# A change to a kernel

A Trainium2 kernel in Tile. Each change is traced through the code before it is run; then its result is given, and at the end why.

## The inputs

From the reference program:

~~~python
D_MODEL = 1024
BATCH = 1
SEQ = 1024
DEPTH = 1
N_MIXERS = 2
EPS = 1e-6
ATT_Q_HEADS = 16
ATT_KV_HEADS = 4
ATT_GROUP = ATT_Q_HEADS // ATT_KV_HEADS
ATT_HEAD_DIM = 64
WINDOW = 128
ATT_BLOCK = 128
REL_BUCKETS = 32
REL_MAX_DIST = 128
RET_HEADS = 4
RET_QK_DIM = D_MODEL // RET_HEADS
RET_V_DIM = 2 * RET_QK_DIM
RET_CHUNK = 128
ROPE_BASE = 10000.0
FFN_HIDDEN = -(-8 * D_MODEL // (3 * 256)) * 256
CHUNK = 64
N_MOD = 6
M_HEADS = 4
M_QK_DIM = 128
M_V_DIM = 256
M_QK_WIDTH = M_HEADS * M_QK_DIM
M_V_WIDTH = M_HEADS * M_V_DIM
CONV_WIDTH = 4
A_HEADS = 8
Q_LORA = 384
KV_LORA = 256
QK_NOPE = 128
QK_ROPE = 64
V_HEAD = 128
A_V_WIDTH = A_HEADS * V_HEAD
ROPE_THETA = 10000.0
Q_BLOCK = 128
N_BRANCHES = 2
IN_SIZES = (M_QK_WIDTH, M_QK_WIDTH, M_V_WIDTH, M_V_WIDTH, M_HEADS, M_HEADS,
            Q_LORA, KV_LORA, QK_ROPE, N_BRANCHES * D_MODEL)
D_IN = sum(IN_SIZES)
IN_SPLIT_POINTS = tuple(sum(IN_SIZES[:i + 1]) for i in range(len(IN_SIZES) - 1))
N_GROUPS = 4
def setup_inputs(seed=0):
    out = dict(first_inputs(seed))
    for name, value in second_inputs(seed + 1).items():
        if name != "x":
            out[name + "_2"] = value
    return out
def setup_inputs(seed=0):
    import zlib
    import numpy as np
    out = dict(_drawn_inputs(seed))
    spreads = {}
    factors = {'att_sink': 64.0,
     'mix_norm_pre': 3.931,
     'mix_norm_post': 2.864,
     'ffn_norm_pre': 2.675,
     'ffn_norm_post': 3.423,
     'mod_b_2': 3.458,
     'norm1_g_2': 8.0,
     'conv_b_2': 8.0,
     'igate_b_2': 64.0,
     'fgate_b_2': 7.545,
     'q_norm_g_2': 8.0,
     'kv_norm_g_2': 8.0,
     'w_uq_2': 3.751,
     'norm2_g_2': 5.39,
     'b_group_2': 7.762,
     'b_router_2': 8.0,
     'final_norm_g_2': 7.517}
    for name, (base, spread) in spreads.items():
        noise = np.random.default_rng([zlib.crc32(name.encode()), seed]).standard_normal(out[name].shape)
        drawn = base * np.exp(spread * noise) if base else spread * noise
        out[name] = __import__('jax').numpy.asarray(drawn.astype(out[name].dtype))
    for name, factor in factors.items():
        out[name] = (out[name] * factor).astype(out[name].dtype)
    return out
~~~

## The kernel

This version passes the check below. Parts that the changes do not touch are left out, as marked.

~~~python
import math
from contextlib import ExitStack
import numpy as np
import concourse.bass as bass
import concourse.tile as tile
from concourse import mybir
from concourse._compat import with_exitstack
F32 = mybir.dt.float32
F32R = mybir.dt.float32r
I32 = mybir.dt.int32
AF = mybir.ActivationFunctionType
OP = mybir.AluOpType
# ... lines 13 to 15 left out
D = 1024
# ... lines 17 to 22 left out
def row_bcast(src, n, parts=128, offset=0):
    return bass.AP(tensor=src.tensor, offset=src.offset + offset, ap=[[0, parts], [1, n]])
class Kernel:
    def __init__(self, ctx, tc, a):
        self.ctx, self.tc, self.nc, self.a = ctx, tc, tc.nc, a
    def consts(self):
        nc, a = self.nc, self.a
        self.const = self.ctx.enter_context(self.tc.tile_pool(name="const", bufs=1))
# ... lines 31 to 35 left out
        self.dram = self.ctx.enter_context(self.tc.tile_pool(name="dram", bufs=1, space=DRAM))
    def pools(self):
        tc, ctx = self.tc, self.ctx
        self.big = ctx.enter_context(tc.tile_pool(name="big", bufs=1))
        self.TL = self.region(3, "TL", F32R)
        self.Y = self.region(1, "Y")
        self.small = ctx.enter_context(tc.tile_pool(name="small", bufs=3))
        self.wp = ctx.enter_context(tc.tile_pool(name="wp", bufs=1))
        self.raw_bufs, self.hl_bufs = 3, 3
        self.k2p = ctx.enter_context(tc.tile_pool(name="k2p", bufs=1))
        self.ps = ctx.enter_context(tc.tile_pool(name="ps", bufs=1, space=PSUM))
    def k4(self, shape, name, dt=F32):
        return self.arena.tile(shape, dt, name=name, tag="k4", bufs=self.k4_bufs)
    def junk(self):
        return self.k2p.tile([128, D], mybir.dt.bfloat16, name="junk", tag="k2", bufs=4)
    def k3(self, shape, name, dt=F32):
        return self.arena.tile(shape, dt, name=name, tag="k3", bufs=8)
    def k2(self, shape, name, dt=F32):
        return self.k2p.tile(shape, dt, name=name, tag="k2", bufs=4)
    def h2(self, shape, name, dt=F32):
        return self.arena.tile(shape, dt, name=name, tag="h2", bufs=8)
    def vx(self, shape, name, dt=F32):
        return self.arena.tile(shape, dt, name=name, tag="vx", bufs=4)
    def region(self, r, name, dt=F32):
        return self.big.tile([128, 8, S], dt, name=name, tag=f"R{r}")
    def pmm(self, shape=(128, 512)):
        return self.ps.tile(list(shape), F32, name="mm", tag="mm", bufs=3)
    def ptp(self, shape=(128, 512)):
        return self.ps.tile(list(shape), F32, name="pt", tag="tp", bufs=2)
    def pss(self, shape=(128, 512)):
        return self.ps.tile(list(shape), F32, name="pss", tag="s", bufs=3)
    def pany(self, shape=(128, 512)):
        self.flip = not getattr(self, "flip", False)
        return self.pmm(shape) if self.flip else self.pss(shape)
# ... lines 70 to 93 left out
    def silu_col(self, cvec, name):
        nc = self.nc
        r = self.k2([8, 128], "crow")
        nc.sync.dma_start(r, cvec.rearrange("o (k p) -> (o k) p", p=128))
        ps = self.ptp()
        nc.tensor.transpose(ps[:, 0:8], r, self.ident[0:8, 0:8])
        out = self.const.tile([128, 8], F32, name=name)
        nc.scalar.activation(out, ps[:, 0:8], AF.Silu)
        return out
    def mod_rows(self, w, j, ccol, out, offset):
        nc = self.nc
        ps = self.pss()
        for k in range(8):
            raw = self.k4([128, D], "mraw")
            nc.sync.dma_start(raw, w[0, k * 128:k * 128 + 128, j * D:j * D + D])
# ... lines 109 to 118 left out
    def sumsq(self, src, junk):
        nc = self.nc
        ss = self.sm("ss", 1)
        nc.scalar.activation(junk, src, AF.Square, accum_out=ss)
        return ss
    def split(self, h, l, src, engine=None):
        self.nc.scalar.activation(h, src, AF.Copy)
        (engine or self.nc.vector).tensor_tensor(l, src, f32(h), op=OP.subtract)
# ... lines 127 to 137 left out
    def raw_unit(self, src, shape=(2, 512)):
        nc = self.nc
        raw = self.wp.tile([128, 1024], F32, name="raw", bufs=self.raw_bufs)
        if not isinstance(src, list):
            src = [src]
        n0 = 0
        raw_v = raw if shape is None else raw[:, :shape[0] * shape[1]].rearrange("p (a b) -> p a b", a=shape[0])
        for s in src:
            if len(src) == 1:
                nc.sync.dma_start(raw_v, s)
            else:
                w = s.shape[-1]
                nc.sync.dma_start(raw_v[:, :, n0:n0 + w], s)
                n0 += w
        return raw
    def wunit(self, src, shape=None, k4=False, dst=None, raw=None):
        n = 1024 if shape is None else shape[0] * shape[1]
        raw = (self.raw_unit(src, shape) if raw is None else raw)[:, :n]
        if dst is not None:
# ... lines 157 to 159 left out
        else:
            h = self.wp.tile([128, 1024], F32R, name="wh", bufs=self.hl_bufs)
            l = self.wp.tile([128, 1024], F32R, name="wl", bufs=self.hl_bufs)
        h, l = h[:, :n], l[:, :n]
        self.split(h, l, raw)
        if shape is not None:
# ... lines 166 to 168 left out
    def mm3(self, ps, triples):
        nc = self.nc
        n = len(triples)
        for i, (ah, al, bh, bl) in enumerate(triples):
            nc.tensor.matmul(ps, ah, bh, start=i == 0, stop=False)
            nc.tensor.matmul(ps, ah, bl, start=False, stop=False)
            nc.tensor.matmul(ps, al, bh, start=False, stop=i == n - 1)
    def mm3_steps(self, ps, triples, per):
        nc = self.nc
        n = len(triples)
        for i, (ah, al, bh, bl) in enumerate(triples):
            nc.tensor.matmul(ps, ah, bh, start=i == 0, stop=False)
            nc.tensor.matmul(ps, ah, bl, start=False, stop=False)
            nc.tensor.matmul(ps, al, bh, start=False, stop=i == n - 1)
            if i % per == per - 1 and i < n - 1:
                yield
# ... lines 185 to 195 stand in the diff
                if k == 0:
# ... lines 197 to 202 stand in the diff
                nc.tensor.matmul(ps[32 * q:32 * q + 32, 0:256], self.one[:, 0:32], acc[:, q * 256:(q + 1) * 256],
                                 start=True, stop=True, tile_position=(0, 32 * q))
            def quad(v):
                t = self.k2([128, 256], "quad")
                nc.sync.dma_start(t, bass.AP(tensor=v.tensor, offset=v.offset, ap=[[256, 4], [0, 32], [1, 256]]))
                return t
            t = self.k2([128, 256], "quad")
            nc.vector.tensor_tensor(t, ps[:, 0:256], quad(b[0, j * D:(j + 1) * D]), op=OP.add)
            if g is not None:
                nc.vector.scalar_tensor_tensor(t, t, g[0], quad(a[g[1]]), op0=OP.add, op1=OP.mult)
            d = self.r[name] = self.dram.tile([1, D], F32, name="r" + name)
            nc.sync.dma_start(d.rearrange("o (q n) -> (o q) n", q=4), t[0:128:32, :])
    def load_cols(self, pool, row, name, n=8):
# ... lines 216 to 218 left out
        ps = self.ptp()
# ... lines 220 to 223 left out
    def block1_attention(self):
# ... lines 225 to 228 left out
        with ExitStack() as ctx:
# ... lines 230 to 235 left out
            self.cc = self.silu_col(a["c"], "cc")
# ... lines 237 to 257 left out
            def x_to_T(half):
# ... lines 259 to 261 left out
                r = self.rstd(ss, 4, 1.0 / D)
# ... lines 263 to 265 left out
                for k in range(8):
                    ps = self.pany()
# ... lines 268 to 271 left out
                    if k % 2 == 0:
                        nc.scalar.activation(t, ps, AF.Copy)
# ... lines 274 to 300 left out
            self.mod_rows(ada_w, 1, self.cc, A1, ab[:, 8:16])
# ... lines 302 to 307 left out
            self.mod_rows(ada_w, 0, self.cc, B1, ab[:, 0:8])
# ... lines 309 to 311 left out
            def project(g, kvu, order, QW=None):
                KH, KL = self.k4([128, S], "KH", F32R), self.k4([128, S], "KL", F32R)
                V = self.arena.tile([128, NT, 64], F32, name="V", tag="v", bufs=2)
                Q = [[None] * 4 for _ in range(2)]
                G[g] = (KH, KL, V, Q)
                for u, half in order:
                    s = slice(half * 512, half * 512 + 512)
                    ps = self.pmm()
                    wh, wl = kvu if u is None else QW[u]
                    yield from self.mm3_steps(ps, [(wh[:, k], wl[:, k], TH[:, k, s], TL[:, k, s])
                                                   for k in range(8)], 3)
                    if u is None:
                        nc.scalar.activation(KH[0:64, s], ps[0:64], AF.Copy)
                        nc.scalar.activation(KH[64:128, s], ps[0:64], AF.Copy)
                        VT = self.k2([64, 512], "VT")
                        nc.scalar.activation(VT, ps[64:128], AF.Copy)
                        for p0 in (0, 64):
                            nc.vector.tensor_tensor(KL[p0:p0 + 64, s], ps[0:64], f32(KH[0:64, s]), op=OP.subtract)
                        if QW is None:
                            QW = q_units(g)
# ... lines 332 to 335 left out
                        nc.scalar.activation(V[:, 4 * half:4 * half + 4], pv, AF.Copy)
# ... lines 337 to 339 left out
                    nc.scalar.activation(qa[0:64], ps[0:64], AF.Copy, scale=0.125)
                    nc.scalar.activation(qb[64:128], ps[64:128], AF.Copy, scale=0.125)
# ... lines 342 to 347 left out
            def scores(g, n, bias):
# ... lines 349 to 376 left out
                for h in range(4):
                    if h == 3:
                        nc.scalar.activation(P[h][:, :w], P[h][:, :w], AF.Copy, scale=den[:, h:h + 1])
# ... lines 380 to 382 left out
            def values(g, n, P):
# ... lines 384 to 386 left out
                for kt in range(k0, k1):
# ... lines 388 to 392 left out
                    nc.scalar.activation(PT, ps, AF.Copy)
# ... lines 394 to 396 left out
                nc.scalar.activation(Y[:, n, 256 * g:256 * g + 256].rearrange("p (a b) -> p a b", a=2),
                                     po, AF.Copy)
            G = {}
            self.r, self.suffix = {}, {"ada": "", "mod": "_2"}
            mods = self.mod_steps("ada", self.cc, (("G1", 2, (0.0, "mix_norm_post")), ("A2", 4, (1.0, "ffn_norm_pre")),
# ... lines 402 to 408 left out
            for n in range(12):
                next(proj)
# ... lines 411 to 414 left out
            for n in range(32):
# ... lines 416 to 424 left out
                for _ in range(STEPS[g][n]):
                    next(proj, None)
                next(mods, None)
                values(g, n, P)
                if g == 3:
                    next(first)
                P = Pn
            for _ in mods:
                pass
            self.wo_raw = [self.raw_unit(self.wo_src(1, k)) for k in range(0, 6, 2)]
            for _ in first:
                pass
# ... lines 437 to 440 left out
    def out_proj(self, i, nh, units):
        TH, TL = self.TH, self.TL
        s = slice(i * 128, i * 128 + 128)
        ps = self.pmm()
        self.mm3(ps, [(TH[:, k, s], TL[:, k, s], units[k // 2][0][:, k % 2], units[k // 2][1][:, k % 2])
                      for k in range(8)])
        self.nc.scalar.activation(self.Y[:, i, nh * 512:nh * 512 + 512], ps, AF.Copy)
    def out_proj_first(self):
        units = [self.wo_unit(0, k) for k in range(0, 6, 2)]
        units.append(self.wo_unit(0, 6, [self.k4([128, D], n, F32R) for n in ("uh", "ul")]))
        for i in range(NT):
            s = slice(i * 128, i * 128 + 128)
            self.split(self.TH[:, :, s], self.TL[:, :, s], self.Y[:, i, :].rearrange("p (k q) -> p k q", k=8))
# ... lines 454 to 457 left out
    def residual_norm(self, i, G, A, xin, xout, xt):
# ... lines 459 to 461 left out
        G, A = view(G), view(A)
# ... lines 463 to 466 left out
        r = self.rstd(ss, 1, 1.0 / D)
# ... lines 468 to 471 left out
        r = self.rstd(ss, 1, 1.0 / D)
        nc.vector.scalar_tensor_tensor(Yi, xt, r, A, op0=OP.mult, op1=OP.mult)
        yield
    def xt_slot(self, i, last=False):
# ... lines 476 to 479 left out
        t = self.wp.tile([128, D], F32, name="xt", tag="raw", bufs=self.raw_bufs) if raw else t4([128, D], "xt")
        return t.rearrange("p (a b) -> p a b", a=2)
    def norms(self, make):
        live = []
        for i in range(NT):
            live.append(make(i))
            for t in live[:-4:-1]:
                next(t, None)
            yield
        for t in live[:-3:-1]:
            next(t)
        yield
        next(live[-1])
        yield
    def bcast(self, row, name):
        t = self.vx([128, D], name)
        self.nc.sync.dma_start(t, row_bcast(row, D))
        return t
    def block_sums(self, B):
        nc, V = self.nc, self.nc.vector
        TH, TL, Y = self.TH, self.TL, self.Y
        two = lambda f, n: [f([128, 2, 512], n, F32R) for _ in range(2)]
# ... lines 502 to 505 left out
        self.T = T = {"00": ([TH[:, k, a] for k in range(4)], [TL[:, k, a] for k in range(4)]),
                      "10": ([TH[:, 4 + k, a] for k in range(4)], [TL[:, 4 + k, a] for k in range(4)]),
                      "11": ([TH[:, 4 + k, b] for k in range(4)], [TL[:, 4 + k, b] for k in range(4)]),
                      "t1": ([TH[:, k, b] for k in range(4)], [TL[:, k, b] for k in range(4)]),
# ... lines 510 to 514 left out
        def low(n, k, t):
            self.split(T[n][0][k], T[n][1][k], t)
        for k in range(4):
            B0, B1 = B[:, k:k + 1], B[:, 4 + k:5 + k]
            t1, t3 = self.k2([128, 512], "t1"), self.k2([128, 512], "t3")
            t2, t4 = self.h2([128, 512], "t2"), self.h2([128, 512], "t4")
# ... lines 521 to 523 left out
            V.scalar_tensor_tensor(t1, p01, B0, x00, op0=OP.add, op1=OP.subtract)
            p11, p10 = transposed(self.pany(), 1, 4 + k), transposed(self.pany(), 0, 4 + k)
            h, l = T["11"][0][k], T["11"][1][k]
            nc.scalar.activation(h, p11, AF.Identity, bias=B1)
            V.scalar_tensor_tensor(t2, p11, B1, t1, op0=OP.add, op1=OP.subtract)
            low("t1", k, t1)
# ... lines 530 to 536 left out
    def left_sums(self, raw, w, s):
        V = self.nc.vector
        a0, a1 = raw[0][:, 0:512], raw[0][:, 512:1024]
        b0, b1 = raw[1][:, 0:512], raw[1][:, 512:1024]
        self.split(w[0], w[1], b1)
        V.tensor_tensor(b1, b0, b1, op=OP.add)
        yield
        V.tensor_tensor(b0, a0, b0, op=OP.subtract)
        V.tensor_tensor(a0, b1, a0, op=OP.subtract)
        yield
        self.split(s[2], s[3], raw[1])
        yield
        V.tensor_tensor(a1, a1, a0, op=OP.subtract)
        self.split(s[0], s[1], raw[0])
        yield
    def left_parts(self, w):
        cut = lambda h, l, n: ([h[:, n * 512 + k * 128:n * 512 + k * 128 + 128] for k in range(4)],
                               [l[:, n * 512 + k * 128:n * 512 + k * 128 + 128] for k in range(4)])
        parts = {"a11": cut(w[0], w[1], 0), "a12": cut(w[0], w[1], 1)}
        if len(w) > 2:
            parts.update(a22=cut(w[2], w[3], 0), s2=cut(w[4], w[5], 0), s4=cut(w[4], w[5], 1),
                         s3=cut(w[6], w[7], 0), s1=cut(w[6], w[7], 1))
        return parts
    def product(self, ps, a, b):
        nc = self.nc
        for k in range(4):
            (ah, al), (bh, bl) = (a[0][k], a[1][k]), (b[0][k], b[1][k])
            nc.tensor.matmul(ps, ah, bh, start=k == 0, stop=False)
            nc.tensor.matmul(ps, ah, bl, start=False, stop=False)
            nc.tensor.matmul(ps, al, bh, start=False, stop=k == 3)
    def block1_ffn(self, dbg=None):
        nc, tc, a = self.nc, self.tc, self.a
        V = nc.vector
        TH, TL, Y = self.TH, self.TL, self.Y
        w_in, w_out = a["ffn_w_in"], a["ffn_w_out"]
        NH = 22
        G1, A2 = self.bcast(self.r["G1"], "G1"), self.bcast(self.r["A2"], "A2")
        B2 = self.load_cols(self.const, self.r["B2"], "B2")
        x1 = self.dram.tile([S, D], F32, name="x1")
        units = [self.wo_unit(1, 0, [self.k4([128, D], n, F32R) for n in ("uh", "ul")], self.wo_raw[0]),
                 self.wo_unit(1, 2, [self.k4([128, D], n, F32R) for n in ("uh", "ul")], self.wo_raw[1]),
                 self.wo_unit(1, 4, [self.vx([128, D], n, F32R) for n in ("uh", "ul")], self.wo_raw[2]),
# ... lines 579 to 582 left out
        for i in range(NT):
            self.out_proj(i, 1, units)
            next(norms)
            if i == 6:
                self.half_to_T(0, B2)
        midd = [self.dram.tile([NH, 128, S], F32, name=n) for n in ("midh", "midl")]
        src = lambda j: [w_in[0, :, c:c + 128].rearrange("(k p) m -> p k m", p=128) for c in (j * 128, (NH + j) * 128)]
        W, TT = {}, {}
        def upper(j, raw):
            W[j] = [self.wp.tile([128, 1024], F32R, name=n, bufs=self.hl_bufs) for n in ("wh", "wl")]
            self.split(W[j][0], W[j][1], raw)
        def prep(j, lone):
            raw = [self.raw_unit(u, (8, 128)) for u in src(j)]
            if not lone:
                upper(j, raw[0])
            yield
            W[j] += [self.k2([128, 512], n, F32R) for n in ("a22h", "a22l")] + [SP[:, j % 2 * 4 + n] for n in range(4)]
            yield from self.left_sums(raw, W[j][2:4], W[j][4:])
        def first_two(j):
            A, T = self.left_parts(W[j]), self.T
            TT[j] = t = {}
            ps = self.pany()
            self.product(ps, A["a11"], T["00"])
            t[0] = self.h2([128, 512], "p1")
            nc.scalar.activation(t[0], ps, AF.Copy)
            yield
            ps = self.pany()
            self.product(ps, A["a12"], T["10"])
            t[2] = self.h2([128, 512], "sa")
            V.tensor_tensor(t[2], ps, t[0], op=OP.add)
            nc.scalar.activation(t[2], t[2], AF.Silu)
        def out(j, half, m):
            s = slice(half * 512, half * 512 + 512)
            h, l = self.h2([128, 512], "mh", F32R), self.h2([128, 512], "ml", F32R)
            self.split(h, l, m)
            for d, t in zip(midd, (h, l)):
                nc.sync.dma_start(d[j, :, s], f32(t))
        def pair(j, early):
            A, T = self.left_parts(W[j]), self.T
            for _ in () if early else first_two(j):
                yield
            t = TT[j]
            def add(dst, src, *ab):
                ps = self.pany()
                self.product(ps, A[ab[0]], T[ab[1]])
                V.tensor_tensor(dst, ps, src, op=OP.add)
                return ps
            yield
            add(t[0], t[0], "s2", "t2")
            yield
            t[1], t[3] = self.h2([128, 512], "u4"), self.h2([128, 512], "c22")
            ps = add(t[1], t[0], "s1", "t1")
            yield
            add(t[0], t[0], "s3", "t3")
            V.tensor_tensor(t[3], ps, t[0], op=OP.add)
            yield
            add(t[0], t[0], "a22", "t4")
            V.tensor_tensor(t[0], t[0], t[2], op=OP.mult)
            out(j, 0, t[0])
            yield
            add(t[1], t[1], "s4", "11")
            nc.scalar.activation(t[1], t[1], AF.Silu)
# ... lines 645 to 678 stand in the diff
        def unit(j, dst):
            U[j] = dst
            self.split(*dst, self.raw_unit(w_out[0, j * 128:(j + 1) * 128, :], None))
        for j in range(5, 8):
            unit(j, wpt())
        OH, OL = self.region(2, "OH", F32R), self.region(3, "OL", F32R)
        for j in range(5):
            unit(j, (OH[:, j], OL[:, j]))
        Y = self.Y = self.region(1, "Y")
        self.x2 = self.dram.tile([S, D], F32, name="x2")
        passes = [list(range(8)), list(range(8, 16)), list(range(16, 22))]
        todo = [(c, i) for c in range(3) for i in range(NT)]
        mts = {}
        def load_mid(c, i):
            p = passes[c]
            mts[c, i] = [f([128, len(p), 128], n, F32R) for f, n in ((self.k4, "mth"), (self.vx, "mtl"))]
            for d, t in zip(midd, mts[c, i]):
# ... lines 696 to 698 left out
        for at, (c, i) in enumerate(todo):
            last = c == 2
            if (c, i) == (1, 6):
                for _ in mods:
                    pass
            if (c, i) == (1, 7):
                G2, A3 = self.bcast(self.r["G2"], "G2"), self.bcast(self.r["A3"], "A3")
                B3 = self.load_cols(self.const, self.r["B3"], "B3")
# ... lines 707 to 709 left out
            pss = [self.pany(), self.pany()]
            order = passes[c] if c else [0, 1, 2, 3, 4, 5, 6, 7]
            for n, j in enumerate(order):
# ... lines 713 to 719 left out
            for nh in range(2):
                q = slice(nh * 512, nh * 512 + 512)
                if c == 0:
                    nc.scalar.activation(Y[:, i, q], pss[nh], AF.Copy)
                else:
                    V.tensor_tensor(Y[:, i, q], Y[:, i, q], pss[nh], op=OP.add)
            if at + 2 < len(todo):
                load_mid(*todo[at + 2])
            if c == 0 and i in (3, 4, 5):
                unit(8 + i - 3, (OH[:, 5 + i - 3], OL[:, 5 + i - 3]))
            if c == 0 and i == 7:
                for j in range(11, 16):
                    unit(j, (OH[:, j - 11], OL[:, j - 11]))
# ... lines 733 to 739 stand in the diff
                    TH, TL = self.TH, self.TL = self.region(2, "TH", F32R), self.region(3, "TL", F32R)
                    norms = self.norms(lambda i: self.residual_norm(
                        i, G2, A3, x1[rows(i), :], self.x2[rows(i), :], self.xt_slot(i, True)))
                next(norms)
                if i == 6:
                    self.half_to_T(0, B3)
        for _ in norms:
            pass
        self.qkd = self.dram.tile([8, 128, S], F32, name="qkd")
        self.convs = [self.conv(m) for m in range(8)]
        first = self.convs[0:3] + [self.gates()]
        for u in first:
            next(u)
        self.half_to_T(1, B3)
        for u in first:
            next(u, None)
    def wcols(self, w, c0, n):
        return self.a[w][0, :, c0:c0 + n].rearrange("(k p) m -> p k m", p=128)
    def kunits(self, w, c0, n, per, k4_from=99, dst=None):
        out = []
        nk = self.a[w].shape[1] // 128
        for u, k in enumerate(range(0, nk, per)):
            m = min(per, nk - k)
            src = self.a[w][0, k * 128:(k + m) * 128, c0:c0 + n].rearrange("(k p) m -> p k m", p=128)
            h, l = self.wunit(src, (m, n), k4=u >= k4_from,
                              dst=None if dst is None else (dst[:, 2 * u], dst[:, 2 * u + 1]))
            out += [(h[:, j], l[:, j]) for j in range(m)]
        return out
    def token_rows(self, ps, i, units):
        s = slice(i * 128, i * 128 + 128)
        self.mm3(ps, [(self.TH[:, k, s], self.TL[:, k, s], units[k][0], units[k][1]) for k in range(8)])
    def col_rows(self, ps, half, u):
        s = slice(half * 512, half * 512 + 512)
        self.mm3(ps, [(u[0][:, k], u[1][:, k], self.TH[:, k, s], self.TL[:, k, s]) for k in range(8)])
    def conv(self, m):
# ... lines 775 to 778 left out
        for half in range(2):
            s = slice(half * 512, half * 512 + 512)
            ps = self.pany()
            self.col_rows(ps, half, u)
            nc.scalar.activation(x[:, s], ps, AF.Copy)
# ... lines 784 to 791 left out
        nc.scalar.activation(o, o, AF.Silu)
        nc.sync.dma_start(self.qkd[m], o)
    def gates(self):
        nc, a = self.nc, self.a
        raw = self.h2([128, 8, 36], "gw")
# ... lines 797 to 799 left out
        gh, gl = self.h2([128, 8, 36], "gwh", F32R), self.h2([128, 8, 36], "gwl", F32R)
        self.split(gh, gl, raw)
# ... lines 802 to 805 left out
        for half in range(2):
            s = slice(half * 512, half * 512 + 512)
            ps = self.pany()
# ... lines 809 to 812 left out
    def block2_proj(self):
        nc, tc, a = self.nc, self.tc, self.a
        dram, const = self.dram, self.const
        W = "w_in_2"
        self.cqd = dram.tile([S, 704], F32, name="cqd")
        self.vd = dram.tile([S, D], F32, name="vd")
        self.od = dram.tile([S, D], F32, name="od")
        self.gd = dram.tile([16, 128, S], F32, name="gd")
        self.ymd = dram.tile([S, D], F32, name="ymd")
        for m in range(3, 8):
            for _ in self.convs[m]:
                pass
# ... lines 825 to 829 left out
        for i in range(NT):
            ps = self.pany((128, 384))
            self.token_rows(ps, i, units)
            cq = self.h2([128, 384], "cq")
            r = self.rstd(self.sumsq(ps, cq), 1, 1.0 / 384)
            nc.scalar.activation(cq, ps, AF.Copy, scale=r)
            nc.sync.dma_start(self.cqd[i * 128:(i + 1) * 128, 0:384], cq)
        units = self.kunits(W, 3464, 320, 3)
        for i in range(NT):
            ps = self.pany((128, 320))
            self.token_rows(ps, i, units)
            ck = self.h2([128, 320], "ck")
            r = self.rstd(self.sumsq(ps[:, 0:256], ck[:, 0:256]), 1, 1.0 / 256)
            nc.scalar.activation(ck[:, 0:256], ps[:, 0:256], AF.Copy, scale=r)
            kr = self.h2([128, 2, 64], "kr")
            nc.scalar.activation(kr[:, 0], ps[:, 256:320], AF.Copy)
            self.rope(ck[:, 256:320], kr[:, 0], kr[:, 1], cs, i, 1)
            nc.sync.dma_start(self.cqd[i * 128:(i + 1) * 128, 384:704], ck)
        self.yd = dram.tile([S, D], F32, name="yd")
        z = self.k4([128, D], "zero")
# ... lines 850 to 852 left out
        for c0, dst, f in ((1024, self.vd, AF.Copy), (2048, self.od, AF.Sigmoid)):
            for nh in range(2):
                units = self.kunits(W, c0 + nh * 512, 512, 2, 3, PU if nh == 0 else None)
                for i in range(NT):
                    ps = self.pany()
# ... lines 858 to 874 left out
        V = nc.vector
        V.scalar_tensor_tensor(T2, T1, -1.0, T1, op0=OP.mult, op1=OP.max)
        nc.scalar.activation(T2, T2, AF.Exp, scale=-1.0)
        V.tensor_scalar(T3, T2, 1.0, None, op0=OP.add)
# ... lines 879 to 881 left out
        V.tensor_tensor(T2, T2, T3, op=OP.mult)
        V.tensor_tensor(T4, T4, T2, op=OP.subtract)
        V.scalar_tensor_tensor(T1, T1, 0.0, T4, op0=OP.min, op1=OP.subtract)
        nc.gpsimd.memset(T3, 1.0)
        nc.gpsimd.memset(T3[:, 0:S:128], 0.0)
        V.tensor_tensor_scan(T2, T3, T1, 0.0, op0=OP.mult, op1=OP.add)
        V.tensor_tensor(LI, LI, T2, op=OP.subtract)
        nc.gpsimd.memset(T3, 0.0)
        V.tensor_copy(T3[:, 128:S:128], T2[:, 127:S - 128:128])
        V.tensor_tensor_scan(T4, T3, LI, 0.0, op0=OP.add, op1=OP.max)
# ... lines 892 to 894 left out
        V.tensor_tensor(T1, T2, T4, op=OP.add)
# ... lines 896 to 903 left out
        ps = self.ptp((128, 8, 2, 4))
# ... lines 905 to 910 left out
    def mlstm(self):
        nc, tc = self.nc, self.tc
        V = nc.vector
# ... lines 914 to 919 left out
        C = self.vx([128, 4, 258], "C")
        vh, vl, Ch, Cl = [self.k4([128, 4, 258], n, F32R) for n in ("vh", "vl", "Ch", "Cl")]
        SDp, qwp, kwp = [self.k4([128, 2, 4, 128], n, F32R) for n in ("SDp", "qwp", "kwp")]
        for c in range(8):
# ... lines 924 to 935 left out
            self.split(vh, vl, v)
            Dm = self.h2([128, 4, 128], "Dm")
# ... lines 938 to 943 left out
            SD = self.h2([128, 4, 128], "SD")
            V.scalar_tensor_tensor(SD, pS, qs, Dm, op0=OP.mult, op1=OP.mult)
            self.split(SDp[:, 0], SDp[:, 1], SD)
            if c > 0:
                qw = self.h2([128, 4, 128], "qw")
                V.scalar_tensor_tensor(qw, qk[:, 0:4], qs, bc[:, 4:8], op0=OP.mult, op1=OP.mult)
                self.split(qwp[:, 0], qwp[:, 1], qw)
            if c < 7:
# ... lines 952 to 954 left out
                kw = self.h2([128, 4, 128], "kw")
                V.tensor_tensor(kw, pk, Dm[:, :, 127:128].to_broadcast([128, 4, 128]), op=OP.mult)
                self.split(kwp[:, 0], kwp[:, 1], kw)
            yield
            for h in range(4):
                pn = self.pany((128, 258))
# ... lines 961 to 963 left out
                self.mm3(pn, terms)
# ... lines 965 to 972 left out
            if c < 7:
                for h in range(4):
                    pC = self.pany((128, 258))
                    self.mm3(pC, [(kwp[:, 0, h], kwp[:, 1, h], vh[:, h], vl[:, h])])
                    if c == 0:
                        V.tensor_copy(C[:, h], pC)
                    else:
                        V.scalar_tensor_tensor(C[:, h], C[:, h], bc[:, 4 + h, 127:128], pC, op0=OP.mult, op1=OP.add)
                self.split(Ch, Cl, C)
            yield
    def block2_mixer(self, dbg=None):
# ... lines 984 to 986 left out
        for m in range(16):
            u = self.wunit(self.wcols("w_in_2", 3784 + m * 128, 128), (8, 128))
            for half in range(2):
                if (m % 2, half) != (1, 1):
                    next(step)
                ps = self.pany()
                self.col_rows(ps, half, u)
                t = self.k2([128, 512], "gt")
                nc.scalar.activation(t, ps, AF.Copy)
                nc.sync.dma_start(self.gd[m, :, half * 512:half * 512 + 512], t)
    def branch_m(self):
# ... lines 998 to 1000 left out
        for half in range(2):
            ys = []
            for i in range(4 * half, 4 * half + 4):
                y = self.k4([128, D], "yt")
# ... lines 1005 to 1007 left out
            for k in range(8):
# ... lines 1009 to 1011 left out
                self.split(TH[:, k, s], TL[:, k, s], ps)
        latents = self.latents()
        for m in range(8):
            u = self.wunit(self.wcols("w_branch_m_2", m * 128, 128), (8, 128))
            for half in range(2):
                next(latents, None)
                s = slice(half * 512, half * 512 + 512)
                g = self.h2([128, 512], "g")
                nc.sync.dma_start(g, self.gd[m, :, s])
                nc.scalar.activation(g, g, AF.Sigmoid)
                ps = self.pany()
# ... lines 1023 to 1025 left out
    def latents(self):
# ... lines 1027 to 1030 left out
        self.CK = [self.vx([128, S], "ck", F32R) for _ in range(4)]
        self.qrd = self.dram.tile([8, 128, S], F32, name="qrd")
        for half in range(2):
# ... lines 1034 to 1039 left out
            for k in range(5):
# ... lines 1041 to 1047 left out
                nc.scalar.activation(h, ps, AF.Copy, scale=g)
# ... lines 1049 to 1052 left out
            for p0 in (0, 64):
                nc.scalar.activation(RC[p0:p0 + 64, 6, s], ps[0:64], AF.Copy)
# ... lines 1055 to 1060 left out
        for k, m in ((0, 2), (2, 1)):
            src = [a["w_uq_2"][0, k * 128:(k + m) * 128, h * 192 + 128:h * 192 + 192]
                   .rearrange("(k p) c -> p k c", p=128) for h in range(8)]
            h, l = self.wunit(src, (m, 512))
            units += [(h[:, j], l[:, j]) for j in range(m)]
        for half in range(2):
            s = slice(half * 512, half * 512 + 512)
            rot = []
            for i in range(4 * half, 4 * half + 4):
                ti = slice(i * 128, i * 128 + 128)
                ps = self.pany()
                self.mm3(ps, [(RC[:, k, ti], RC[:, 3 + k, ti], units[k][0], units[k][1]) for k in range(3)])
                r = self.h2([128, 512], "rot")
# ... lines 1074 to 1077 left out
            for p in range(4):
# ... lines 1079 to 1082 left out
                nc.scalar.activation(q[0:64, 0], ps[0:64], AF.Copy)
                nc.scalar.activation(q[64:128, 1], ps[64:128], AF.Copy)
# ... lines 1085 to 1089 left out
    def mla(self):
        nc, a = self.nc, self.a
        V = nc.vector
# ... lines 1093 to 1096 left out
        pair = {}
        head = {}
        def project(h):
            if h % 2 == 0:
# ... lines 1101 to 1104 left out
                pair[h] = pair[h + 1] = (uq, uk, [self.k4([128, 4, 2, 128], "va", F32R) for _ in range(4)])
            uq, uk, va = pair[h]
# ... lines 1107 to 1111 left out
            for half in range(2):
                s = slice(half * 512, half * 512 + 512)
                ps = self.pmm()
                self.mm3(ps, [(uq[0][:, k, j * 128:j * 128 + 128], uq[1][:, k, j * 128:j * 128 + 128],
                               RC[:, k, s], RC[:, 3 + k, s]) for k in range(3)])
                self.split(QK[:, b, s], QK[:, b + 1, s], ps)
                ps = self.pmm()
                self.mm3(ps, [(uk[0][:, k, j * 256:j * 256 + 128], uk[1][:, k, j * 256:j * 256 + 128],
                               CK[k][:, s], CK[2 + k][:, s]) for k in range(2)])
                self.split(QK[:, b + 2, s], QK[:, b + 3, s], ps)
                yield
            if j == 0:
                vh, vl = [u.rearrange("p k (h c) -> p k h c", h=2)[:, :, :, 128:256] for u in uk]
                for i in range(0, NT, 2):
                    ps = self.pmm((128, 2, 256))
                    for t in range(2):
                        ti = slice((i + t) * 128, (i + t) * 128 + 128)
                        self.mm3(ps[:, t], [(CK[k][:, ti], CK[2 + k][:, ti], vh[:, k], vl[:, k]) for k in range(2)])
                    d = slice(i % 4, i % 4 + 2)
                    self.split(va[i // 4][:, d].rearrange("p a h c -> p (a h c)"),
# ... lines 1132 to 1135 left out
        def scores(h, n):
# ... lines 1137 to 1142 left out
            for j, k0 in enumerate(range(0, nk, 512)):
# ... lines 1144 to 1161 left out
            for j, (ps, w) in enumerate(pss):
                p = self.h2([128, 512], "P")
# ... lines 1164 to 1175 left out
        def values(h, m, PP):
            va = pair[h][2]
            j = h % 2
            po = self.pmm((128, 256))
            for kp in range(m + 1):
# ... lines 1181 to 1186 left out
                self.split(ph.rearrange("p a b -> p (a b)"), pl.rearrange("p a b -> p (a b)"),
# ... lines 1188 to 1194 left out
            nc.scalar.activation(YA[:, h, m * 256:m * 256 + 256], po, AF.Copy)
        for _ in project(0):
            pass
        P = [scores(0, 0), scores(0, 1)]
        for i in range(32):
            h, m = divmod(i, 4)
            if m == 0:
                nxt = project(h + 1) if h < 7 else iter(())
            if m < 3:
                Pn = [scores(h, 2 * m + 2), scores(h, 2 * m + 3)]
                next(nxt, None)
            else:
                for _ in nxt:
                    pass
# ... lines 1209 to 1212 left out
    def merge(self, dbg=None):
        nc, a = self.nc, self.a
        H, L = self.region(1, "YH", F32R), self.region(3, "YL", F32R)
        for k in range(8):
            self.split(H[:, k], L[:, k], self.YA[:, k])
        MH = self.MH = self.region(2, "MH", F32R)
        Gm, A4 = self.k4([128, D], "Gm"), self.k4([128, D], "A4r")
        u3 = [self.k4([128, 1024], n, F32R) for n in ("uh", "ul")]
        ML = self.ML = [f([128, S], "mgl", F32R) for f in [self.vx] * 4 + [self.k4] * 4]
        for m in range(8):
            u = self.wunit(self.wcols("w_branch_a_2", m * 128, 128), (8, 128))
            for half in range(2):
                s = slice(half * 512, half * 512 + 512)
                g, t = self.h2([128, 512], "g"), self.h2([128, 512], "tm")
# ... lines 1227 to 1229 left out
                ps = self.pany()
                self.mm3(ps, [(u[0][:, k], u[1][:, k], H[:, k, s], L[:, k, s]) for k in range(8)])
# ... lines 1232 to 1235 left out
                nc.scalar.activation(mh, gt, AF.Copy)
# ... lines 1237 to 1240 left out
        nc.sync.dma_start(Gm, row_bcast(self.r["Gm"], D))
        B4 = [self.k2([128, 512], "B4r") for _ in range(2)]
        for name, dst in (("A4", [A4[:, 0:512], A4[:, 512:1024]]), ("B4", B4)):
            for m in range(2):
                t = self.k2([128, 512], "mrow")
                nc.sync.dma_start(t, row_bcast(self.r[name], 512, offset=512 * m))
                for n in range(2):
                    nc.scalar.activation(dst[n].rearrange("t (k p) -> t k p", k=4)[:, :, m * 64:m * 64 + 64],
                                         t.rearrange("t (p k) -> t k p", k=8)[:, 4 * n:4 * n + 4], AF.Copy)
        self.A4, self.B4 = [self.load_cols(self.const, self.r[n], n) for n in ("A4", "B4")]
        wr = self.router_setup()
        units = []
        for nh in range(2):
            for k in range(0, 8, 2):
                src = a["w_out_2"][0, k * 128:k * 128 + 256, nh * 512:nh * 512 + 512].rearrange("(k p) m -> p k m", p=128)
# ... lines 1256 to 1299 left out
        ps = self.pss((128, 36))
        for k in range(8):
            nc.tensor.matmul(ps, self.B4[:, k:k + 1].to_broadcast([128, 128]), wr[:, k], start=k == 0, stop=k == 7)
        nc.vector.tensor_tensor(self.rbias, self.rbias, ps, op=OP.add)
# ... lines 1304 to 1324 left out
    def route(self, i, wr, A4, B4):
        nc, V = self.nc, self.nc.vector
# ... lines 1327 to 1347 left out
        V.scalar_tensor_tensor(L, lg, r, self.rbias, op0=OP.mult, op1=OP.add)
        G, E = L[:, 0:4], L[:, 4:36].rearrange("p (g x) -> p g x", g=4)
        gm, gi, gs, ge, gx = tmp(1), tmp(1), tmp(1), tmp(4), tmp(4)
        V.tensor_reduce(gm, G, axis=X, op=OP.max)
        V.tensor_scalar(gx, G, gm, None, op0=OP.subtract)
        nc.scalar.activation(ge, gx, AF.Exp, accum_out=gs)
        V.tensor_tensor(h, h, A4, op=OP.mult)
# ... lines 1355 to 1359 left out
        V.tensor_reduce(gi, gx, axis=X, op=OP.max)
# ... lines 1361 to 1375 left out
        V.tensor_tensor(m[1], m[1], m[0], op=OP.subtract)
        nc.scalar.activation(m[1], m[1], AF.Exp)
        V.scalar_tensor_tensor(d, m[1], 1.0, gs, op0=OP.add, op1=OP.mult)
# ... lines 1379 to 1381 left out
        ps = self.pss((128, 32))
        nc.tensor.matmul(ps, self.tri, cnt, start=True, stop=False)
        nc.tensor.matmul(ps, self.one, self.Cs, start=False, stop=True)
        V.tensor_tensor(self.Cs, self.Cs, cnt, op=OP.add)
        qq, pos = tmp(64).rearrange("p (c x) -> p c x", c=2), self.POS[:, i]
        V.tensor_tensor(qq, ps[:, None, :].to_broadcast([128, 2, 32]), self.OH[:, i], op=OP.mult)
        V.tensor_reduce(pos, qq, axis=X, op=OP.add)
# ... lines 1389 to 1398 left out
    def overflow_tables(self):
        nc, V, const = self.nc, self.nc.vector, self.const
# ... lines 1401 to 1410 left out
        V.tensor_scalar(nov, cs, 128.0, None, op0=OP.is_gt)
# ... lines 1412 to 1414 left out
        V.tensor_tensor(ovs, end, nov, op=OP.subtract)
        q, blk, pm = f("oq", [8, 2]), f("oblk", [8, 2]), f("opm", [8, 2])
        V.tensor_scalar(q, POS, 128.0, None, op0=OP.is_ge)
# ... lines 1418 to 1423 left out
        V.tensor_reduce(blk, t, axis=mybir.AxisListType.X, op=OP.add)
        V.tensor_tensor(blk, blk, q, op=OP.add)
        V.tensor_scalar(q, q, 1.0, None, op0=OP.min)
        V.tensor_tensor(blk, blk, q, op=OP.mult)
        V.tensor_scalar(blk, blk, -1.0, None, op0=OP.add)
        ps = self.pmm((128, 32))
# ... lines 1430 to 1447 left out
        ot, _, ow = self.unpack(ps, 16)
        self.ovd = [self.dram.tile([16, 128], d, name=f"ovd{j}") for j, d in enumerate((I32, F32))]
        pt = self.ptp((128, 2, 128))
        for j, (d, src) in enumerate(zip(self.ovd, (ot, ow))):
# ... lines 1452 to 1465 left out
        V = self.nc.vector
# ... lines 1467 to 1504 left out
        raw = self.free.pop(0)
# ... lines 1506 to 1510 left out
        i, n, raw = unit or self.loaded.pop(0)
# ... lines 1512 to 1532 left out
        ps = self.pss((128, 2, 256))
# ... lines 1534 to 1559 left out
    def experts(self):
        nc, tc = self.nc, self.tc
        wp = lambda n, tag, dt, shape: self.wp.tile([128] + shape, dt, name=n, tag=tag, bufs=3)
# ... lines 1563 to 1596 left out
        for _ in last:
# ... lines 1598 to 1600 left out
        FG, Ge = self.h4, self.k4([128, D], "Ge")
# ... lines 1602 to 1620 left out
        nc, V = self.nc, self.nc.vector
# ... lines 1622 to 1667 left out
    def dump(src=None):
# ... lines 1669 to 1718 left out
~~~

## The check

Each version is built for the chip and then run in the instruction-level simulator with its race detector on. The run must end, and the outputs must be finite and agree with the reference within bounds. A version can fail by a data race, a semaphore race, a deadlock, NaN or inf, wrong values, a read of memory that it has not written, or a refusal by the build. The simulator fills memory that was never written with NaN and refuses most reads of bytes that still belong to an earlier tile. Tile gives a tile its slot at its first write; tiles of one tag take their slots in the order in which the code first writes them, while other ready work may be reordered; a deadlock over slots is found when the kernel is built.

## Change 1, to the kernel above

~~~diff
--- before.py
+++ after.py
@@ -185,11 +185,11 @@
     def all_mods(self, *groups):
         for g in groups:
             yield from self.mod_steps(*g)
-    def mod_steps(self, m, cc, vectors):
+    def mod_steps(self, m, cc, vectors, late=0, wl=False):
         nc, a = self.nc, self.a
         w, b = a[m + "_w" + self.suffix[m]], a[m + "_b" + self.suffix[m]]
         for name, j, g in vectors:
-            acc = self.k4([128, D], "acc")
+            acc = self.wp.tile([128, D], F32, name="acc", tag="wl", bufs=self.hl_bufs) if wl else self.k4([128, D], "acc")
             for k in range(8):
                 raw = self.wp.tile([128, 1024], F32, name="raw", bufs=self.raw_bufs)
                 nc.sync.dma_start(raw, w[0, k * 128:(k + 1) * 128, j * D:(j + 1) * D])
@@ -197,6 +197,8 @@
                     nc.vector.tensor_scalar(acc, raw, cc[:, 0:1], None, op0=OP.mult)
                 else:
                     nc.vector.scalar_tensor_tensor(acc, raw, cc[:, k:k + 1], acc, op0=OP.mult, op1=OP.add)
+                yield
+            for _ in range(late):
                 yield
             ps = self.pany()
             for q in range(4):
@@ -645,34 +647,69 @@
             V.tensor_tensor(t[3], t[3], t[1], op=OP.mult)
             out(j, 1, t[3])
             del W[j], TT[j]
-        EARLY = 3
-        for j in range(EARLY):
-            upper(j, self.raw_unit(src(j)[0], (8, 128)))
+        C = []
+        for u in src(0):
+            C += [self.wp.tile([128, 1024], F32R, name=n, bufs=self.hl_bufs) for n in ("wh", "wl")]
+            self.split(C[-2], C[-1], self.raw_unit(u, (8, 128)))
+        upper(1, self.raw_unit(src(1)[0], (8, 128)))
         self.T = {"00": ([TH[:, k, 0:512] for k in range(4)], [TL[:, k, 0:512] for k in range(4)]),
                   "10": ([TH[:, 4 + k, 0:512] for k in range(4)], [TL[:, 4 + k, 0:512] for k in range(4)])}
-        early = [first_two(j) for j in range(EARLY)]
+        parts = [self.left_parts(C[0:2]), self.left_parts(C[2:4])]
+        kept = []
+        def usual_first():
+            for n, A in enumerate(parts):
+                ps = self.pany()
+                self.product(ps, A["a11"], self.T["00"])
+                p = self.h2([128, 512], "p1")
+                nc.scalar.activation(p, ps, AF.Copy)
+                yield
+                ps = self.pany()
+                self.product(ps, A["a12"], self.T["10"])
+                t = self.h2([128, 512], "c1")
+                V.tensor_tensor(t, ps, p, op=OP.add)
+                kept.extend((p, t))
+                if n == 0:
+                    nc.scalar.activation(t, t, AF.Silu)
+                    yield
+            V.tensor_tensor(t, t, kept[1], op=OP.mult)
+            out(0, 0, t)
+        def usual_second():
+            for A, p in zip(parts, (kept[0], kept[2])):
+                ps = self.pany()
+                self.mm3(ps, [(A[x][0][k], A[x][1][k], self.T[y][0][k], self.T[y][1][k])
+                              for x, y in (("a11", "t1"), ("a12", "11")) for k in range(4)])
+                V.tensor_tensor(p, ps, p, op=OP.add)
+                if p is kept[0]:
+                    nc.scalar.activation(p, p, AF.Silu)
+            V.tensor_tensor(p, p, kept[0], op=OP.mult)
+            out(0, 1, p)
+        f = usual_first()
         for _ in norms:
-            next(early[0], None)
-        for f in early[:2]:
-            for _ in f:
-                pass
+            next(f, None)
+        for _ in f:
+            pass
+        f = first_two(1)
         for k, _ in enumerate(self.block_sums(B2)):
-            if k == 1:
-                for _ in early[2]:
-                    pass
+            next(f, None)
+        usual_second()
         SP = self.region(1, "SP", F32R)
-        for _ in prep(0, True):
+        for _ in prep(1, True):
             pass
-        for j in range(NH):
-            nxt = prep(j + 1, j + 1 < EARLY) if j + 1 < NH else iter(())
-            for _ in pair(j, j < EARLY):
+        cc2 = self.silu_col(a["c_2"], "cc2")
+        mods = self.all_mods(("ada", self.cc, (("G2", 5, (0.0, "ffn_norm_post")),), 3, True),
+                             ("mod", cc2, (("A3", 1, (1.0, "norm1_g_2")), ("B3", 0, None), ("Gm", 2, None),
+                                           ("A4", 4, (1.0, "norm2_g_2"))), 3, True))
+        for j in range(1, NH):
+            nxt = prep(j + 1, False) if j + 1 < NH else iter(())
+            for n, _ in enumerate(pair(j, j == 1)):
                 next(nxt, None)
+                if j > 1 and n in (0, 2, 4):
+                    next(mods, None)
             for _ in nxt:
                 pass
-        cc2 = self.silu_col(a["c_2"], "cc2")
-        mods = self.all_mods(("ada", self.cc, (("G2", 5, (0.0, "ffn_norm_post")),)),
-                             ("mod", cc2, (("A3", 1, (1.0, "norm1_g_2")), ("B3", 0, None), ("Gm", 2, None),
-                                           ("A4", 4, (1.0, "norm2_g_2")), ("B4", 3, None), ("Ge", 5, None))))
+        for _ in mods:
+            pass
+        mods = self.all_mods(("mod", cc2, (("B4", 3, None), ("Ge", 5, None)), 3))
         wide = lambda f: [f([128, 1024], n, F32R) for n in ("oh", "ol")]
         wpt = lambda: [self.wp.tile([128, 1024], F32R, name=n, bufs=self.hl_bufs) for n in ("wh", "wl")]
         U = {}
@@ -733,7 +770,7 @@
             if c == 1 and i < 6:
                 unit(16 + i, wpt() if i < 3 else wide(self.k4))
             if c < 2:
-                for _ in range(5):
+                for _ in range(2):
                     next(mods, None)
             else:
                 if i == 0:
~~~

### Trace

1. The hunks, in order.
 - `mod_steps` gains `late` and `wl`. `acc` may come from `wp` tag "wl" instead of k4, and `late` extra yields precede the closing matmuls.
 - In `block1_ffn`, Strassen column j=0 is replaced by a plain product (`C`, `usual_first`, `usual_second`), touching wh, wl, raw, h2, PSUM mm/s and j=0 of both `midd` tensors.
 - `first_two(1)` is interleaved with `block_sums`, and the loop starts at j=1.
 - `silu_col("c_2")` moves up, and five modulation vectors run inside the loop. B4 and Ge stay for later.
 - The later pump drops from 5 to 2 steps per token tile.

2. `usual_first` by hand. `src(0)` gives columns 0 and 22*128, gate and up. `raw_unit(u, (8, 128))` puts k-slices at k*128, so `cut(...,0)` is k=0..3 (a11) and `cut(...,1)` is k=4..7 (a12). For n=0, p = a11·"00" and t = a12·"10" + p, which is the full 8-slice contraction for half 0, then Silu. For n=1 the same gives up. The tail multiplies the last t by `kept[1]`, the silu'd gate, and calls `out(0, 0, t)`. `pair` forms the same product, with `t[2]` the silu'd gate.

3. Does `usual_second` add the right term for half 1? `block_sums` writes `V.scalar_tensor_tensor(t1, p01, B0, x00, op0=OP.add, op1=OP.subtract)`, so "t1" holds x01 − x00. Then a11·t1 + a12·"11" + p = a11·x01 − a11·x00 + a12·x11 + a11·x00. The p added is `kept[0]` or `kept[2]`, both still the bare a11·"00": Silu went onto t, not p. The result is a11·x01 + a12·x11. The final product is up times `kept[0]`, by then silu'd. The sign works out.

4. Operands live at that point? `self.T` is reset inside `block_sums`, before `usual_second()`. "00" and "10" are slices of the first half of TH/TL. The printed writes of `block_sums` go to "11" and "t1", half b. `first_two(1)` needs two nexts (one yield, then the end); the removed code depended on `k == 1` being reached, so there are at least two. Hence `TT[1]` is complete before `pair(1, True)`.

5. h2, 8 slots. `usual_first` peaks at p, p, t, mh, ml: 5. After `out(0, 0)`, two p's remain. `first_two(1)` adds two and each `block_sums` trip adds t2 and t4: 6. The removed version held three pairs plus t2 and t4: 8. `usual_second` adds mh and ml to four live tiles. The count is smaller than before.

6. wh/wl, 3 slots each. `C` takes two and `upper(1)` the third. `upper(2)`, at j=1, n=0, follows `usual_second`, the last reader of `C`. In the loop W[j], W[j+1] and one `acc` make three. A new `acc` is first written after the matmuls that read the old one. `acc` is 1024 F32, 4096 bytes, the same as an F32R wl tile. After the loop `for _ in mods` ends the last acc before `wpt()` takes three pairs.

7. raw, 3 slots. `prep(j+1)` holds two from n=0 to n=4, and each mod step uses one short-lived raw: 3. SP indices: `prep(1)` writes 4..7, `prep(2)` writes 0..3, alternating as `pair` reads them.

8. Yield counts. A non-early `pair` yields six times (n=0..5), so mods get three nexts for each of j=2..21, 60 in all. Five vectors of 8+3 yields are 55, and the tails fall in calls 12, 23, 34, 45 and 56. Call c sits at n=2·((c−1)%3): the tails come at n=4, 2, 0, 4, 2.

9. Suspicion: k2, 4 slots, at those tails. At n=1 `prep(j+1)` first writes a22h and a22l, while those of j are live until `add(t[0], t[0], "a22", "t4")` after n=4. So four k2 slots are held when call 12 (j=5, n=4) or call 23 (j=9, n=2) emits `quad`. In code order the quad has no slot until a later instruction finishes. Is it a cycle? Ready work may be reordered past the waiting DMA, so the question is what the a22 product needs.

10. Following it: the product reads W[j]'s a22 tiles and "t4", writes a `pany` tile and updates t[0]. No quad result is among those. The mod's `ps` holds one PSUM slot of a three-slot tag. At n=2 the pair's following allocations are s1, s3 and a22, alternating tags, so at most two land on either tag, and the earlier ones are drained by VectorE adds that use no quad. The next raw and `acc` do not read the quad either. The product therefore runs and frees two slots: quad(b) and t take them, quad(b) frees after the add, and quad(a) takes its place. a22 of j+2 is first written after these in tag order, and t frees once its DMA to `d` finishes. There is waiting but no cycle. At n=0 (call 34) only two a22 tiles are live and the tail fits directly.

11. `silu_col` before the loop: k2 holds a22h and a22l of 1 plus "crow", 3 of 4, and its PSUM tile is on tag tp, which the loop's printed code does not use.

12. Later pump. B4 and Ge give 22 yields, the last tail at call 23. Two per step puts that in step index 11, (c, i) = (1, 3). The old 56 yields at five per step put the last tail, call 57, in index 11 as well, so k4 pressure from `wide(self.k4)` ends at the same place. k4_bufs is not printed, but acc's occupancy there is unchanged. A3, B3 and G2 exist before (1, 7); B4 and Ge are drained at (1, 6).

13. Coverage and legality. j=0 of both `midd` tensors gets both halves from `out(0, 0)` and `out(0, 1)`, and j=1..21 come from `pair`. The new VectorE adds take one PSUM input each, within the Trainium skill's rule of at most one for a VectorE instruction. Each new accumulation is one start-to-stop group on its own [128, 512] tile, one bank. `SP` takes region 1 after `block_sums`, as before.

14. Forecast: no certain fault found. The riskiest place is the k2 quad while both a22 pairs hold all four slots. What closes it is that `add(t[0], t[0], "a22", "t4")` depends on nothing behind the quad. The residual risk is a slot deadlock at the build. The version should pass.

Verdict before the run: it passes the check (chance of passing: 80 in 100).

### Result

The version passed the check. It also gave the right result on a Trainium2 chip.

## Why change 1 passed

A near version deadlocked:

~~~text
DeadlockException: Deadlock detected!
Tile wl_7751 (needed by I-7755, InstTensorTensor from kernel.py::126) is waiting for a slot of tag 'wl' (without tag= or offset=, a tile's tag is its name) of pool 'wp' (bufs=3); all of that tag's slots are held by acc_7524, wl_7739, wl_7745.
Tile mtl_7962 (needed by I-7964, InstDMACopy from kernel.py::730) is waiting for a slot of tag 'vx' of pool 'arena8' (bufs=4); all of that tag's slots are held by mtl_7781, mtl_7785, mtl_7841, mtl_7903.
[cut]
~~~

From that version to this one:

~~~diff
--- before.py
+++ after.py
@@ -186,9 +186,9 @@
         for g in groups:
             yield from self.mod_steps(*g)
-    def mod_steps(self, m, cc, vectors, late=0):
+    def mod_steps(self, m, cc, vectors, late=0, wl=False):
         nc, a = self.nc, self.a
         w, b = a[m + "_w" + self.suffix[m]], a[m + "_b" + self.suffix[m]]
         for name, j, g in vectors:
-            acc = self.wp.tile([128, D], F32, name="acc", tag="wl", bufs=self.hl_bufs) if late else self.k4([128, D], "acc")
+            acc = self.wp.tile([128, D], F32, name="acc", tag="wl", bufs=self.hl_bufs) if wl else self.k4([128, D], "acc")
             for k in range(8):
                 raw = self.wp.tile([128, 1024], F32, name="raw", bufs=self.raw_bufs)
@@ -697,7 +697,7 @@
             pass
         cc2 = self.silu_col(a["c_2"], "cc2")
-        mods = self.all_mods(("ada", self.cc, (("G2", 5, (0.0, "ffn_norm_post")),), 3),
+        mods = self.all_mods(("ada", self.cc, (("G2", 5, (0.0, "ffn_norm_post")),), 3, True),
                              ("mod", cc2, (("A3", 1, (1.0, "norm1_g_2")), ("B3", 0, None), ("Gm", 2, None),
-                                           ("A4", 4, (1.0, "norm2_g_2")), ("B4", 3, None), ("Ge", 5, None)), 3))
+                                           ("A4", 4, (1.0, "norm2_g_2"))), 3, True))
         for j in range(1, NH):
             nxt = prep(j + 1, False) if j + 1 < NH else iter(())
@@ -708,4 +708,7 @@
             for _ in nxt:
                 pass
+        for _ in mods:
+            pass
+        mods = self.all_mods(("mod", cc2, (("B4", 3, None), ("Ge", 5, None)), 3))
         wide = lambda f: [f([128, 1024], n, F32R) for n in ("oh", "ol")]
         wpt = lambda: [self.wp.tile([128, 1024], F32R, name=n, bufs=self.hl_bufs) for n in ("wh", "wl")]
~~~

The tightest place is tag "wl" of pool `wp`, with 3 slots. In the column loop W[j], W[j+1] and one `acc` fill it. Directly afterwards `for j in range(5, 8): unit(j, wpt())` takes all three for units that token tile 0 already needs. An `acc` in "wl" should therefore be closed before these units are taken.

The loop gives 3 × 20 = 60 nexts, and the five vectors passed with `3, True` have 55 yields, so the last tail runs in call 56. B4 and Ge start afterwards with `wl` false, so their `acc` goes to k4. The drain `for _ in mods` finds nothing left and is only a guard.

The near version chose "wl" whenever `late` was set and passed seven vectors, 77 yields. B4's `acc` started in call 56 and was still open at call 60. The message shows `acc_7524, wl_7739, wl_7745` holding the tag while `wl_7751`, needed by the subtraction in `split`, waits for a slot: likely B4's `acc` and units 5 and 6, with unit 7 waiting.

The cycle behind it is likely this, since the message is cut: at two nexts per tile the tail comes in tile 3's pump, behind eight `pany` tiles, while tags mm and s have six slots and every tile needs unit 7. The slot-order rule comes from the check's description.

The trace in hindsight. The forecast was right. Step 6 reached the place that decided it, "one `acc` make three", but step 14 ranked the k2 quad as riskiest.

Step 6 is false in "After the loop `for _ in mods` ends the last acc": by step 8's own count the fifth tail is call 56 of 60, so the last `acc` ends inside the loop. The short vector list and the k4 choice keep "wl" free.

Step 4 leaned on left-out lines of `block_sums`, and step 12 on the unprinted `k4_bufs`. Step 12 is also false in two places. The k4 pressure from `wide(self.k4)` does not end at (1, 3): it begins there, for units 19 to 21 of the last pass, and what ends in that step is the last `acc`. By the same count B4 and Ge are finished in that step, so the drain at (1, 6) finds nothing left. The pass settles the quad question of steps 9 and 10 for the build: no slot cycle exists there. The chip's right result is a separate run.

To carry over. When a generator's accumulator moves into a tag that a later phase fills completely with long-lived tiles, count its yields against the nexts given before that phase, and check that no accumulator is still open when the phase begins.
